# A change to a kernel

A Trainium2 kernel in raw Bass. Each change is traced through the code before it is run; then its result is given, and at the end why.

## The inputs

From the reference program:

~~~python
D_MODEL = 2048
BATCH = 1
SEQ = 256
DEPTH = 1
CHUNK = 64
Q_BLOCK = 128
FOX_HEADS = 8
FOX_HEAD_DIM = 128
FOX_WIDTH = FOX_HEADS * FOX_HEAD_DIM
HG_HEADS = 8
HG_KEY_DIM = 128
HG_VAL_DIM = 128
HG_KW = HG_HEADS * HG_KEY_DIM
HG_VW = HG_HEADS * HG_VAL_DIM
PEER_HEADS = 8
PEER_NKEYS = 128
PEER_EXPERTS = PEER_NKEYS * PEER_NKEYS
PEER_DKEY = 256
PEER_HALF = PEER_DKEY // 2
PEER_TOPK = 16
PEER_TOK_BLOCK = 128
EPS = 1e-6
SPLIT_SIZES = (FOX_WIDTH, FOX_WIDTH, FOX_WIDTH, FOX_HEADS,
               HG_KW, HG_KW, HG_VW, HG_VW,
               D_MODEL, D_MODEL)
N_IN = sum(SPLIT_SIZES)
kernel_name = "fox_hgrn2_peer_gated_hybrid"
_drawn_inputs = setup_inputs
def setup_inputs(seed: int = 0) -> dict:
    key = jax.random.key(seed)
    ks = jax.random.split(key, 16)
    f32 = jnp.float32
    nrm = lambda k, shape, s: (jax.random.normal(k, shape, f32) * s)
    return {
        "x": nrm(ks[0], (BATCH, SEQ, D_MODEL), 1.0),
        "norm1_g": 1.0 + nrm(ks[1], (DEPTH, D_MODEL), 0.02),
        "w_in": nrm(ks[2], (DEPTH, D_MODEL, N_IN), D_MODEL ** -0.5),
        "fox_f_bias": 2.0 + nrm(ks[3], (DEPTH, FOX_HEADS), 0.1),
        "hg_lb_logits": nrm(ks[4], (DEPTH + 1, HG_KW), 0.1),
        "hg_norm_g": 1.0 + nrm(ks[5], (DEPTH, HG_VW), 0.02),
        "w_a_up": nrm(ks[6], (DEPTH, FOX_WIDTH, D_MODEL), FOX_WIDTH ** -0.5),
        "w_b_up": nrm(ks[7], (DEPTH, HG_VW, D_MODEL), HG_VW ** -0.5),
        "w_o": nrm(ks[8], (DEPTH, D_MODEL, D_MODEL), D_MODEL ** -0.5),
        "norm2_g": 1.0 + nrm(ks[9], (DEPTH, D_MODEL), 0.02),
        "peer_wq": nrm(ks[10], (DEPTH, D_MODEL, PEER_HEADS * PEER_DKEY), D_MODEL ** -0.5),
        "peer_keys": nrm(ks[11], (DEPTH, PEER_HEADS, 2, PEER_NKEYS, PEER_HALF), PEER_HALF ** -0.5),
        "peer_u": nrm(ks[12], (DEPTH, PEER_EXPERTS, D_MODEL), D_MODEL ** -0.5),
        "peer_v": nrm(ks[13], (DEPTH, PEER_EXPERTS, D_MODEL), (PEER_HEADS * PEER_TOPK) ** -0.5),
        "norm_f_g": 1.0 + nrm(ks[14], (D_MODEL,), 0.02),
    }
def setup_inputs(seed=0):
    import zlib
    import numpy as np
    out = dict(_drawn_inputs(seed))
    spreads = {}
    factors = {'norm1_g': 4.518,
     'fox_f_bias': 3.882,
     'hg_lb_logits': 8.0,
     'hg_norm_g': 21.357,
     'norm2_g': 64.0,
     'norm_f_g': 7.763}
    for name, (base, spread) in spreads.items():
        noise = np.random.default_rng([zlib.crc32(name.encode()), seed]).standard_normal(out[name].shape)
        drawn = base * np.exp(spread * noise) if base else spread * noise
        out[name] = __import__('jax').numpy.asarray(drawn.astype(out[name].dtype))
    for name, factor in factors.items():
        out[name] = (out[name] * factor).astype(out[name].dtype)
    return out
~~~

## The kernel

This version passes the check below. Parts that the changes do not touch are left out, as marked.

~~~python
import numpy as np
import concourse.bass as bass
from concourse import mybir
from contextlib import ExitStack
P = 128
S = 256
NT = S // P
D = 2048
KD = D // P
H = 8
HW = H * P
GW = 512
# ... lines 13 to 15 left out
TOPK = 16
NSEL = H * TOPK
# ... lines 18 to 23 left out
G_HQF, G_HIG, G_FQK, G_FV, G_GA, G_AUP, G_GB, G_WO, G_WQ, G_END = 0, 4, 8, 12, 14, 18, 22, 30, 34, 38
# ... lines 25 to 27 left out
    return (HW if narrow else D) // P // UK
UNIT0 = [sum(units_of(i) for i in range(g)) for g in range(G_END + 1)]
# ... lines 30 to 45 stand in the diff
    uses = [("vectors", 0)] + [(f"h{n}", n % 2) for n in range(4)]
    for lv in range(MASKED):
# ... lines 48 to 50 left out
    for pair in range(4):
# ... lines 52 to 60 left out
def use_number(name):
    half, count = half_of(name), 0
    for other, h in USES:
# ... lines 64 to 69 stand in the diff
class Chain:
    def __init__(self, engine, sem):
        self.engine, self.sem, self.n, self.turn = engine, sem, 0, 0
    def link(self, instruction):
        self.n += 1
        instruction.then_inc(self.sem, 1)
        self.engine.wait_ge(self.sem, self.n + self.turn)
    def enter(self, i, links):
        self.turn, self.start, self.links = i * links, self.n, links
    def leave(self, turns):
        assert self.n - self.start == self.links, (self.n - self.start, self.links)
        self.n, self.turn = self.start + self.links * turns, 0
def build(nc, x, norm1_g, w_in, fox_f_bias, hg_lb_logits, hg_norm_g, w_a_up, w_b_up, w_o, norm2_g,
          peer_wq, peer_keys, peer_u, v_gather, v_dense, norm_f_g, out):
    fp32, u32, f32r = mybir.dt.float32, mybir.dt.uint32, mybir.dt.float32r
    ALU, ACT, AX = mybir.AluOpType, mybir.ActivationFunctionType, mybir.AxisListType
    ds = bass.ds
# ... lines 87 to 94 left out
    u_rows = peer_u.rearrange("l e d -> (l e) d")
    ctx = ExitStack()
    with ctx:
        def sb(name, shape, dt=fp32):
            return ctx.enter_context(nc.sbuf_tensor(name, shape, dt))
        def sem(name):
            return ctx.enter_context(nc.semaphore(name))
# ... lines 102 to 105 left out
        wff = sb("wff", [P, KD, H])
        wff_hi, wff_lo = sb("wff_hi", [P, KD, H], f32r), sb("wff_lo", [P, KD, H], f32r)
        ff_bias = sb("ff_bias", [H, 1])
        c_tok = sb("c_tok", [P, NT, H])
        lb = sb("lb", [P, 4, H])
# ... lines 111 to 119 stand in the diff
        def at(name, kib, shape, dt=fp32):
            return nc.alloc_sbuf_tensor_at(name, [P, *shape], dt, offset=arena_at + int(kib * 1024))
        X = at("X", 0, [NT, D])
        hT_hi = at("hT_hi", 16, [KD, S], f32r)
        hT_lo = at("hT_lo", 32, [KD, S], f32r)
        raw = at("raw", 48, [2, UK, GW])
        w_hi = at("w_hi", 64, [2, UK, GW], f32r)
        w_lo = at("w_lo", 80, [2, UK, GW], f32r)
        slots = at("slots", 32, [SLOTS, D])
        scores = at("scores", 16, [NT, 16, P])
        Z1 = at("Z1", 96, [16 * S])
        h2T_hi = at("h2T_hi", 96, [KD, S], f32r)
        N1 = at("N1", 112, [NT, D])
        ob_hi = at("ob_hi", 112, [H, S], f32r)
        ob_lo = at("ob_lo", 120, [H, S], f32r)
        Z2 = at("Z2", 128, [16 * S])
        h2T_lo = at("h2T_lo", 128, [KD, S], f32r)
        ya_hi = at("ya_hi", 128, [H, S], f32r)
# ... lines 138 to 140 left out
        T2 = at("T2", 168, [16 * S])
        A2 = at("A2", 184, [3 * HW])
        masks = at("masks", 196, [LEVELS, P])
        weight_of1 = at("weight_of1", 32, [P, P])
        weight_of = [[at(f"weight_of0_{q}", kib, [P // PIECES, P]) for q, kib in enumerate((16, 128, 144, 168))],
# ... lines 146 to 149 left out
        gain_f = at("gain_f", 16, [D])
        starts = [at(f"starts{n}", kib, [CW]) for n, kib in enumerate((123, 125.5, 195, 197.5, 165.5))]
        ff_room = at("ff_room", 200, [2 * KB])
        room = [0]
        def carve(name, *shape, dt=fp32):
# ... lines 155 to 161 stand in the diff
        spot = [0]
        def spare(name, *shape, dt=fp32):
# ... lines 164 to 166 left out
        topv, topf, topi = spare("topv", 16, TOPK), spare("topf", 16, TOPK), spare("topi", 16, TOPK, dt=u32)
        best = spare("best", NT, NSEL)
        expert = at("expert", 200, [NT, NSEL], u32)
        bpos, bposf, rest = spare("bpos", 3, NSEL, dt=u32), spare("bposf", 3, NSEL), spare("rest", 2 * P)
        ij = spare("ij", NT, 2, NSEL)
# ... lines 172 to 182 left out
        level = [T2[:, 0:8 * S], T2[:, 8 * S:16 * S]]
        hg_gain = T2[:, 0:HW]
        prob = T2[:, 2 * HW:2 * HW + 2 * 384].rearrange("p (a s) -> p a s", a=2)
        probT = T2[:, 3 * HW:3 * HW + 2 * 384].rearrange("p (a s) -> p a s", a=2)
        squares = T2[:, 0:4 * GW].rearrange("p (a n) -> p a n", n=GW)
        gain2 = T1[:, 0:D]
        cand, hot = T2[:, 0:2 * S], T2[:, 2 * S:4 * S]
        attn = A2[:, 0:2 * HW].rearrange("p (u s) -> p u s", s=P)
        attn_across = A2[:, 2 * HW:3 * HW].rearrange("p (h s) -> p h s", s=P)
        yaT = A2[:, 0:2 * HW].rearrange("p (h s) -> p h s", h=H)
        keys_sb = A2[:, 0:2 * HW].rearrange("p (u d) -> p u d", d=P)
        ff = T2[0:H, 0:4 * S].rearrange("p (n s) -> p n s", s=S)
        neg_c = ff_room[0:H, 0:S]
        iota_p = ff_room[:, S:S + P]
        acc = ctx.enter_context(nc.psum_tensor("acc", [P, 2, 2 * GW], fp32))
        scr = ctx.enter_context(nc.psum_tensor("scr", [P, 2, 2 * GW], fp32))
# ... lines 199 to 201 left out
        unit_done, group_done = sem("unit_done"), sem("group_done")
        acc_free = [sem("acc_free0"), sem("acc_free1")]
# ... lines 204 to 207 left out
        r_ready, h2_ready = sem("r_ready"), sem("h2_ready")
# ... lines 209 to 222 left out
        ga_ready, gb_ready, gb_used = sem("ga_ready"), sem("gb_ready"), sem("gb_used")
        merged_hi, merged_split = sem("merged_hi"), sem("merged_split")
        keys_in, gain2_in, gain_f_in, keys_copied, q_copied = sem("keys_in"), sem("gain2_in"), sem("gain_f_in"), sem("keys_copied"), sem("q_copied")
        h_used = sem("h_used")
        shifted, gate_exp, expert_ready = sem("shifted"), sem("gate_exp"), sem("expert_ready")
# ... lines 228 to 237 stand in the diff
        e_hi_ready, e_ready, v_hi_ready, v_ready, v_used = (
            sem("e_hi_ready"), sem("e_ready"), sem("v_hi_ready"), sem("v_ready"), sem("v_used"))
# ... lines 240 to 242 left out
        def _(sp):
# ... lines 244 to 247 left out
            def load(src, cols, m, u, wait=True):
                if wait:
                    sp.wait_ge(lo_ready, u - 1)
                    sp.sem_inc(granted_w, 1)
                sp.dma_start(raw[:, m % 2, :, :], src[:, m * UK:(m + 1) * UK, cols]).then_inc(raw_landed[m % 2], 16)
# ... lines 253 to 257 left out
            for m in range(4):
                load(w_in_d, slice(COL_HQ, COL_HQ + GW), m, m, wait=m >= 2)
            sp.dma_start(wff[:, :, :], w_in_d[:, :, COL_FF:COL_FF + H]).then_inc(small_in, 16)
# ... lines 261 to 292 left out
        def _(pool):
            g = nc.gpsimd
            steps = Chain(pool, pool_step)
# ... lines 296 to 323 left out
            for lv in range(LEVELS):
# ... lines 325 to 331 left out
                if lv < LEVELS - 2:
                    last = g.tensor_tensor(e_up, b_up, ref, ALU.subtract)
# ... lines 334 to 338 left out
                           ).then_inc(hg_gain_in, 16)
            pool.wait_ge(ya_split, 2)
# ... lines 341 to 376 stand in the diff
                    pool.wait_ge(v_used, 2 * P // PIECES)
                    pool.dma_start(gain_f[:, :], norm_f_g.rearrange("(l f) -> l f", l=1).partition_broadcast(P)
                                   .rearrange("q l f -> q (l f)")).then_inc(gain_f_in, 16)
                if s == CRING - 1:
                    pool.wait_ge(scattered, 2 + NT * P // SC)
                if s >= CRING:
                    pool.wait_ge(x_added, s - CRING + 1)
                pool.sem_inc(granted, 1)
# ... lines 385 to 388 left out
        def _(act):
            a = nc.scalar
            def hi(g, m, i=0, per=0):
# ... lines 392 to 395 left out
                a.activation(w_hi[:, m % 2, :, :], raw[:, m % 2, :, :], ACT.Copy).then_inc(hi_ready, 1)
# ... lines 397 to 400 left out
            a.activation(N1[:, 1, :], X[:, 1, :], ACT.Square, accum_out=stat[:, 0, 1:2]).then_inc(squared, 1)
# ... lines 402 to 404 left out
            def split_hi(name, to, ready):
                half = half_of(name)
                act.wait_ge(scr_ready[half], use_number(name))
                a.activation(to, scr[:, half, :].rearrange("p (k s) -> p k s", k=to.shape[1]),
                             ACT.Copy).then_inc(ready, 1)
# ... lines 410 to 463 left out
            def exps(pair):
                for n in range(4 * pair, 4 * pair + 4):
# ... lines 466 to 469 left out
                    a.activation(p, p, ACT.Exp, bias=fstat[:, 0, n:n + 1],
                                 accum_out=fstat[:, 1, n:n + 1]).then_inc(exp_ready, 1)
# ... lines 472 to 524 left out
            def square_x(n):
                act.wait_ge(normed, 4 + n + 1)
                for t in range(NT):
                    done = 1 + NT * n + t
                    act.wait_ge(squared, done)
                    a.activation(squares[:, done % 4, :], X[:, t, n * GW:(n + 1) * GW], ACT.Square,
                                 accum_out=stat[:, 5, 4 * t + n:4 * t + n + 1]).then_inc(squared, 1)
# ... lines 532 to 546 left out
            for t in range(NT):
                a.activation(N1[:, t, :], N1[:, t, :], ACT.Copy, scale=stat[:, 3, t:t + 1]).then_inc(h2_ready, 1)
            hi(G_WQ + 1, 2)
            hi(G_WQ + 1, 3)
# ... lines 551 to 602 stand in the diff
                    act.wait_ge(v_used, 4 * pair - 4)
                q, at0 = 2 * pair // (P // PIECES), 2 * pair % (P // PIECES)
                for t in range(NT):
                    last = a.activation(e_hi[:, pair % 2, t, :],
                                        weight_of[t][q][:, at0:at0 + 2, :].rearrange("p a s -> p (a s)"), ACT.Copy)
                last.then_inc(e_hi_ready, 1)
            high_e(0)
            for n in range(BLOCKS):
# ... lines 611 to 613 left out
                a.activation(v_hi[:, n % 2, :], v_raw[n % RAWS][:, :], ACT.Copy).then_inc(v_hi_ready, 1)
# ... lines 615 to 617 left out
            for n in range(NT):
                act.wait_ge(y_summed, n + 1)
                a.activation(junk, X[:, n, :], ACT.Square, accum_out=stat[:, 0, n:n + 1]).then_inc(squared, 1)
# ... lines 621 to 624 left out
        def _(dve):
# ... lines 626 to 632 stand in the diff
            def lo(g, m):
# ... lines 634 to 639 left out
            def inverse_root(n, width, count):
                m, root, r, s = (stat[:, k, 0:n] for k in (1, 2, 3, 4))
                v.tensor_scalar(m, stat[:, 0, 0:n], 1.0 / width, EPS, ALU.mult, ALU.add).then_inc(mean_ready, 1)
# ... lines 643 to 648 left out
            def lo_h(n, second=False):
                half = scratch(f"h2{n}" if second else f"h{n}")
                done, to_hi, to_lo = (4 + n + 1, h2T_hi, h2T_lo) if second else (n + 1, hT_hi, hT_lo)
                dve.wait_ge(h_hi_ready, done)
# ... lines 653 to 655 left out
                dve.wait_ge(h_ready, done)
                dve.sem_inc(scr_free[half], 1)
            half = scratch("vectors")
            link(v.tensor_copy(vecT[:, :], scr[:, half, 0:16]))
            dve.sem_inc(scr_free[half], 1)
# ... lines 661 to 686 left out
            def copy_group(g, to):
                dve.wait_ge(group_done, g + 1)
                src = acc[:, g % 2, :]
                if len(to.shape) == 3:
                    src = src.rearrange("p (t n) -> p t n", t=NT)
# ... lines 692 to 903 left out
            def times_ya(n):
                dve.wait_ge(group_done, G_AUP + n + 1)
                dve.wait_ge(ga_ready, n + 1)
                part = T1[:, n * 2 * GW:(n + 1) * 2 * GW]
# ... lines 908 to 941 left out
            def add_yb(n):
# ... lines 943 to 946 left out
                part = T1[:, n * 2 * GW:(n + 1) * 2 * GW]
# ... lines 948 to 976 left out
            def add_residual(n):
                dve.wait_ge(group_done, G_WO + n + 1)
                cols = slice(n * GW, (n + 1) * GW)
                part = X[:, :, cols]
                link(v.tensor_tensor(part, part, acc[:, n % 2, :].rearrange("p (t n) -> p t n", t=NT), ALU.add))
                dve.sem_inc(acc_free[n % 2], 1)
                dve.wait_ge(gain2_in, 16)
                v.tensor_tensor(N1[:, :, cols], part, gain2[:, cols].unsqueeze(1).to_broadcast([P, NT, GW]),
                                ALU.mult).then_inc(normed, 1)
# ... lines 986 to 1003 left out
            dve.sem_inc(r_ready, 1)
            def top16(values, src, indices):
                w = src.shape[1]
                link(v.max(values[:, 0:8], src))
                v.max_index(indices[:, 0:8], values[:, 0:8], src)
                link(v.match_replace(rest[:, 0:w], values[:, 0:8], src, -3.0e38))
                link(v.max(values[:, 8:16], rest[:, 0:w]))
# ... lines 1011 to 1042 stand in the diff
                dve.sem_inc(q_copied, 1)
            def copy_scores(n):
                half = scratch(f"score{n}")
                for t in range(NT):
                    link(v.tensor_scalar(scores[:, t, 4 * n:4 * n + 4, :],
# ... lines 1048 to 1057 stand in the diff
                copy_q(n - 1)
                lo(G_WQ + n, 2)
                copy_scores(n - 1)
                if n < 3:
                    top_keys(0, 2 * n - 2)
                lo(G_WQ + n, 3)
# ... lines 1064 to 1092 stand in the diff
                dve.wait_ge(gate_exp, t + 1)
# ... lines 1094 to 1106 stand in the diff
                dve.wait_ge(ij_landed, t + 1)
                v.tensor_copy(ijT[:, t, :, :], scr[:, 0, 0:2 * P].rearrange("p (c s) -> p c s", c=2)
                              ).then_inc(ij_ready, 1)
                dve.wait_ge(ij_ready, t + 1)
            def copy_gate(t):
                dve.wait_ge(gate_landed, t + 1)
# ... lines 1113 to 1141 stand in the diff
                for t in range(NT):
                    last = v.tensor_tensor(e_lo[:, pair % 2, t, :],
                                           weight_of[t][q][:, at0:at0 + 2, :].rearrange("p a s -> p (a s)"),
                                           e_hi[:, pair % 2, t, :].bitcast(fp32), ALU.subtract)
                last.then_inc(e_ready, 1)
            def add_start(s):
# ... lines 1148 to 1151 left out
                v.scalar_tensor_tensor(out=X[:, t, 0:CW], in0=starts[s % CRING][:, :], scalar=weight[:, t, k:k + 1],
                                       in1=X[:, t, 0:CW], op0=ALU.mult, op1=ALU.add).then_inc(x_added, 1)
# ... lines 1154 to 1164 left out
            dve.wait_ge(x_added, NT * NSEL)
            y = [acc[:, :, :].rearrange("p a n -> p (a n)"), scr[:, :, :].rearrange("p a n -> p (a n)")]
            dve.wait_ge(v_used, 2 * BLOCKS)
            for t in range(NT):
                v.tensor_tensor(X[:, t, CW:D], y[t][:, 0:DW], X[:, t, CW:D], ALU.add).then_inc(y_summed, 1)
# ... lines 1170 to 1172 left out
            for n in range(2 * NT):
                t, cols = n // 2, slice(n % 2 * D // 2, (n % 2 + 1) * D // 2)
                v.scalar_tensor_tensor(out=X[:, t, cols], in0=X[:, t, cols], scalar=stat[:, 3, t:t + 1],
                                       in1=gain_f[:, cols], op0=ALU.mult, op1=ALU.mult).then_inc(y_ready, 1)
        @block.tensor
        def _(pe):
            t_ = nc.tensor
            def enter(name):
                if use_number(name) > 1:
                    pe.wait_ge(scr_free[half_of(name)], use_number(name) - 1)
                return half_of(name)
            def done(name, last):
                last.then_inc(scr_ready[half_of(name)], 1)
            def transposed_unit(g, m, src, i=0, per=0):
# ... lines 1187 to 1191 left out
                for k in range(UK):
                    kk = m * UK + k
                    for f in range(FB):
                        to, cols = acc[:, g % 2, f * S:(f + 1) * S], slice(f * P, (f + 1) * P)
# ... lines 1196 to 1202 left out
            def natural_unit(g, m, src, i=0, per=0):
# ... lines 1204 to 1208 left out
                for k in range(UK):
                    kk = m * UK + k
                    for t in range(NT):
                        to, cols = acc[:, g % 2, t * GW:(t + 1) * GW], slice(t * P, (t + 1) * P)
# ... lines 1213 to 1306 left out
            def logits(pair):
                half = enter(f"qk{pair}")
                for b in range(2):
                    h = 2 * pair + b
                    for t in range(NT):
                        at0, width = b * GW + (0, P)[t], (t + 1) * P
                        to = scr[:, half, at0:at0 + width]
# ... lines 1314 to 1415 left out
            def turn_ij(t):
                if t:
                    pe.wait_ge(ij_ready, t)
                pe.wait_ge(expert_ready, 4 * t + 4)
                for c in range(2):
                    last = t_.transpose(scr[:, 0, c * P:(c + 1) * P], ij[:, t, c, :], ident[:, :])
                last.then_inc(ij_landed, 1)
# ... lines 1423 to 1451 stand in the diff
                e_cols = slice(n % 2 * P, (n % 2 + 1) * P)
                for c in range(2):
                    pe.wait_ge(v_ready, 2 * n + c + 1)
                    for t in range(NT):
                        flat = (acc, scr)[t][:, :, :].rearrange("p a n -> p (a n)")
                        eh, el = e_hi[:, n // 2 % 2, t, e_cols], e_lo[:, n // 2 % 2, t, e_cols]
                        for at0, end in VPIECES[c]:
                            to, cols = flat[:, at0:end], slice(at0, end)
# ... lines 1460 to 1484 left out
~~~

## The check

Each version is built for the chip and then run in the instruction-level simulator with its race detector on. The run must end, and the outputs must be finite and agree with the reference within bounds. A version can fail by a data race, a semaphore race, a deadlock, NaN or inf, wrong values, a read of memory that it has not written, or a refusal by the build. The simulator fills memory that was never written with NaN and refuses most reads of bytes that still belong to an earlier tile.

## Change 1, to the kernel above

~~~diff
--- before.py
+++ after.py
@@ -30,16 +30,20 @@
 LEVELS = 8
 MASKED = LEVELS - 1
 SLOTS = 8
-ROUNDS = H * TOPK // SLOTS
+GATHERS = NT * NSEL
+FOUR = 4
+GROUPS = GATHERS // FOUR
 SC = 4
 CW = 640
 DW = D - CW
 VHALF = (slice(0, 768), slice(768, DW))
 VPIECES = (((0, 512), (512, 768)), ((768, 1024), (1024, DW)))
 BLOCKS = P
+BATCHES = P // SC
 CRING = 5
 RAWS = 3
 PIECES = 4
+SPREAD_FROM, SPREAD_TWICE = 44, 52
 NEG = -1.0e30
 TANH_A, TANH_B = 0.7978845608028654, 0.044715
 def scratch_uses():
@@ -64,6 +68,12 @@
         count += h == half
         if other == name:
             return count
+def on_pool(q):
+    return q % FOUR == FOUR - 1 and q != GATHERS - 1
+def spread(g):
+    twice = 2 * max(0, g - SPREAD_TWICE)
+    first = max(0, min(g, SPREAD_TWICE) - SPREAD_FROM) + twice
+    return range(first, first + (g >= SPREAD_FROM) + (g >= SPREAD_TWICE))
 def halves(a, size):
     blocks = a.rearrange("p (n u h) -> p n u h", u=2, h=size // 2)
     return blocks[:, :, 0, :], blocks[:, :, 1, :]
@@ -111,9 +121,7 @@
         stat = sb("stat", [P, 6, 16])
         fstat = sb("fstat", [P, 3, 16])
         iota16 = sb("iota16", [P, TOPK])
-        stage = sb("stage", [P, 2, SLOTS], u32)
         gsum = sb("gsum", [P, 2, H])
-        ij_stage = sb("ij_stage", [P, 2, SC])
         KB = 256
         arena_at = (nc.sbuf_base + 31) // 32 * 32
         sb("arena", [P, 202 * KB])
@@ -155,7 +163,7 @@
             lo, room[0] = room[0], room[0] + int(np.prod(shape)) * 4
             assert room[0] <= 16 * 1024
             return nc.alloc_sbuf_tensor_at(name, [P, *shape], dt, offset=arena_at + 96 * 1024 + lo)
-        weight, gate, hid = carve("weight", NT, NSEL), carve("gate", NSEL), carve("hid", 3, NSEL)
+        weight, gate, hid = carve("weight", NT, NSEL), carve("gate", NSEL), carve("hid", 4, NSEL)
         ijT, gateT = carve("ijT", NT, 2, P), carve("gateT", NT, P)
         hot_a, hot_b = carve("hot_a", 2, SC, P), carve("hot_b", 2, SC, P)
         hot_a1 = at("hot_a1", 160, [4, SC, P])
@@ -228,10 +236,11 @@
         granted, granted_w = sem("granted"), sem("granted_w")
         row_landed = [sem(f"row_landed{j}") for j in range(SLOTS)]
         row_used = [sem(f"row_used{j}") for j in range(SLOTS)]
+        h2_rows, product_ready = sem("h2_rows"), sem("product_ready")
         tanh_in, tanh_ready, weight_ready = sem("tanh_in"), sem("tanh_ready"), sem("weight_ready")
         ij_landed, ij_ready, gate_landed, gateT_ready = sem("ij_landed"), sem("ij_ready"), sem("gate_landed"), sem("gateT_ready")
         a_dist, a_ready, b_hot_ready, hot_used, scattered = (
-            sem("a_dist"), [sem("a_ready0"), sem("a_ready1_even"), sem("a_ready1_odd")], sem("b_hot_ready"), sem("hot_used"), sem("scattered"))
+            sem("a_dist"), [sem("a_ready0"), sem("a_ready1_pool"), sem("a_ready1_dve"), sem("a_ready1_act")], sem("b_hot_ready"), sem("hot_used"), sem("scattered"))
         start_landed = [sem(f"start_landed{j}") for j in range(CRING)]
         x_added = sem("x_added")
         v_landed = [sem(f"v_landed{j}") for j in range(RAWS)]
@@ -341,36 +350,35 @@
             pool.dma_start(keys_sb, keys_d).then_inc(keys_in, 16)
             pool.wait_ge(merged_split, 4)
             pool.dma_start(gain2, norm2_g.partition_broadcast(P).rearrange("q l f -> q (l f)")).then_inc(gain2_in, 16)
-            for t in range(NT):
-                for pair in range(4):
-                    pool.wait_ge(expert_ready, 4 * t + pair + 1)
-                    first_round = t * ROUNDS + pair * ROUNDS // 4
-                    with pool.Fori(0, ROUNDS // 8) as i:
-                        steps.enter(i, 2)
-                        for side in range(2):
-                            steps.link(g.tensor_copy(stage[:, side, :], expert[:, t, ds(
-                                pair * NSEL // 4 + (2 * i + side) * SLOTS, SLOTS)]))
-                            for j in range(SLOTS):
-                                if t == 0 and pair == 0 and side == 0 and j == 2:
-                                    pool.wait_ge(group_done, G_END)
-                                pool.wait_ge(row_used[j], 1 + first_round + 2 * i + side)
-                                pool.sem_inc(granted, 1)
-                                pool.indirect_dma_start(
-                                    slots[:, j, :], None, u_rows,
-                                    bass.IndirectOffsetOnAxis(ap=stage[:, side, j:j + 1], axis=0)
-                                ).then_inc(row_landed[j], 16)
-                        steps.leave(ROUNDS // 8)
-            with pool.Fori(0, P // SC // 4) as i:
-                steps.enter(i, 2)
-                for side in range(2):
-                    pool.wait_ge(hot_used, P // SC - 1 + 2 * (2 * i + side))
-                    steps.link(g.tensor_copy(ij_stage[:, side, :], ijT[:, 1, 0, ds((2 * i + side) * 2 * SC, SC)]))
-                    pool.sem_inc(granted, 1)
-                    for c in range(SC):
-                        last = g.tensor_scalar(hot_a1[:, 2 * side, c, :], iota_p, ij_stage[:, side, c:c + 1], None,
-                                               ALU.is_equal)
-                    last.then_inc(a_ready[1], 1)
-                steps.leave(P // SC // 4)
+            def gather(q):
+                t, k, j = q // NSEL, q % NSEL, q % SLOTS
+                if k % (2 * TOPK) == 0:
+                    pool.wait_ge(expert_ready, q // (2 * TOPK) + 1)
+                if q == 2:
+                    pool.wait_ge(group_done, G_END)
+                if q >= SLOTS:
+                    pool.wait_ge(row_used[j], q // SLOTS)
+                pool.sem_inc(granted, 1)
+                pool.indirect_dma_start(slots[:, j, :], None, u_rows,
+                                        bass.IndirectOffsetOnAxis(ap=expert[:, t, k:k + 1], axis=0)
+                                        ).then_inc(row_landed[j], 16)
+            def product(q):
+                j = q % SLOTS
+                pool.wait_ge(row_landed[j], 16 * (q // SLOTS + 1))
+                g.tensor_tensor(slots[:, j, :], slots[:, j, :], N1[:, q // NSEL, :], ALU.mult).then_inc(product_ready, 1)
+            pool.wait_ge(h2_ready, NT)
+            for n in range(GROUPS):
+                for q in range(FOUR * n, FOUR * n + FOUR):
+                    gather(q)
+                if n:
+                    product(FOUR * n - 1)
+            for n in range(0, BATCHES, 2):
+                pool.wait_ge(hot_used, BATCHES + n - 1)
+                pool.sem_inc(granted, 1)
+                for c in range(SC):
+                    last = g.tensor_scalar(hot_a1[:, n % 4, c, :], iota_p, ijT[:, 1, 0, n * SC + c:n * SC + c + 1], None,
+                                           ALU.is_equal)
+                last.then_inc(a_ready[1], 1)
             pool.wait_ge(h_used, 2)
             for s in range(NT * NSEL):
                 if s == NSEL:
@@ -551,52 +559,67 @@
             with act.Fori(0, 2) as i:
                 for m in range(4):
                     hi(G_WQ + 2, m, i, 4)
-            def scatter_out(t, n, done, pieces):
-                act.wait_ge(hot_used, 2 + done + 1)
-                src = acc[:, n % 2, 0:SC * P].rearrange("p (s a) -> p s a", a=P)
+            def rows_to_psum(t):
+                act.wait_ge(h2_ready, NT)
                 if t:
-                    a.activation(weight_of1[:, :, ds(pieces, SC)].rearrange("p a s -> p s a"), src, ACT.Copy
+                    for q in range(NSEL - SLOTS, NSEL):
+                        if not on_pool(q):
+                            act.wait_ge(row_used[q % SLOTS], q // SLOTS + 1)
+                for half in range(2):
+                    if t == 0:
+                        act.wait_ge(acc_free[half], 1 + G_END // 2)
+                    a.activation(acc[:, half, :], N1[:, t, half * 2 * GW:(half + 1) * 2 * GW], ACT.Copy
+                                 ).then_inc(h2_rows, 1)
+            def sum_product(q):
+                act.wait_ge(product_ready, q // FOUR + 1)
+                row = slots[:, q % SLOTS, :]
+                a.activation(row, row, ACT.Copy, accum_out=hid[:, q // NSEL, q % NSEL:q % NSEL + 1]
+                             ).then_inc(row_used[q % SLOTS], 1)
+            def weight_curves(t):
+                act.wait_ge(shifted, t + 1)
+                a.activation(gate[:, :], gate[:, :], ACT.Exp).then_inc(gate_exp, 1)
+                act.wait_ge(tanh_in, t + 1)
+                a.activation(hid[:, 2, :], hid[:, 2, :], ACT.Tanh).then_inc(tanh_ready, 1)
+            def scatter_out(t, n):
+                act.wait_ge(hot_used, 2 + t * BATCHES + n + 1)
+                src = scr[:, n % 2, SC * P:2 * SC * P].rearrange("p (s a) -> p s a", a=P)
+                tokens = slice(n * SC, (n + 1) * SC)
+                if t:
+                    a.activation(weight_of1[:, :, tokens].rearrange("p a s -> p s a"), src, ACT.Copy
                                  ).then_inc(scattered, 1)
                     return
                 for q in range(PIECES):
                     w = P // PIECES
-                    to = weight_of[t][q][:, :, ds(pieces, SC)].rearrange("p a s -> p s a")
+                    to = weight_of[t][q][:, :, tokens].rearrange("p a s -> p s a")
                     last = a.activation(to, src[:, :, q * w:(q + 1) * w], ACT.Copy)
                 last.then_inc(scattered, 1)
-            def hot_first(t, side, n, made):
-                act.wait_ge(hot_used, P // SC - 1 + n if t else 1 + n)
-                to = (hot_a, hot_a1)[t]
+            def hot_first(t, n):
+                act.wait_ge(hot_used, BATCHES + n - 1 if t else 1 + n)
+                to = hot_a1[:, n % 4, :, :] if t else hot_a[:, n % 2, :, :]
                 for c in range(SC):
-                    last = a.activation(to[:, side, c, :], iota_p, ACT.Abs, scale=-1.0,
-                                        bias=ijT[:, t, 0, ds(n * SC + c, 1)])
+                    last = a.activation(to[:, c, :], iota_p, ACT.Abs, scale=-1.0,
+                                        bias=ijT[:, t, 0, n * SC + c:n * SC + c + 1])
                 last.then_inc(a_dist, 1)
-                act.wait_ge(a_dist, 1 + made)
-                a.activation(to[:, side, :, :], to[:, side, :, :], ACT.Relu, scale=-1.0,
-                             bias=1.0).then_inc(a_ready[2 * t], 1)
-            for t in range(NT):
-                act.wait_ge(shifted, t + 1)
-                a.activation(gate[:, :], gate[:, :], ACT.Exp).then_inc(gate_exp, 1)
-                act.wait_ge(tanh_in, t + 1)
-                a.activation(hid[:, 1, :], hid[:, 1, :], ACT.Tanh).then_inc(tanh_ready, 1)
-                if t == 0:
+                act.wait_ge(a_dist, BATCHES + n // 4 + 1 if t else n + 1)
+                a.activation(to, to, ACT.Relu, scale=-1.0, bias=1.0).then_inc(a_ready[3 if t else 0], 1)
+            rows_to_psum(0)
+            for i in range(GROUPS):
+                if i == GROUPS // 2 - 1:
+                    rows_to_psum(1)
+                if i < GROUPS - 1:
+                    sum_product(FOUR * i + FOUR - 1)
+                if i == GROUPS // 2 + 1:
+                    weight_curves(0)
                     act.wait_ge(ij_ready, 1)
-                    with act.Fori(0, P // SC // 4) as i:
-                        for k in range(4):
-                            n = 4 * i + k
-                            hot_first(0, k % 2, n, n)
-                            scatter_out(0, k, n, n * SC)
-            hot_first(1, 1, 1, P // SC)
-            def four_batches(i, last=False):
-                for k in range(4):
-                    n = 4 * i + k
-                    if k == 0:
-                        hot_first(1, 3, n + 3, P // SC + 1 + 2 * i)
-                    if k == 2 and not last:
-                        hot_first(1, 1, n + 3, P // SC + 2 + 2 * i)
-                    scatter_out(1, k % 2, P // SC + n, n * SC)
-            with act.Fori(0, P // SC // 4 - 1) as i:
-                four_batches(i)
-            four_batches(P // SC // 4 - 1, True)
+                for n in spread(i):
+                    hot_first(0, n)
+                    scatter_out(0, n)
+            weight_curves(1)
+            act.wait_ge(ij_ready, 2)
+            for n in range(BATCHES):
+                if n % 4 == 0:
+                    hot_first(1, n + 3)
+                scatter_out(1, n)
             act.wait_ge(scattered, 2 + NT * P // SC)
             def high_e(pair):
                 if pair >= 2:
@@ -626,7 +649,7 @@
             v = nc.vector
             steps = Chain(dve, dve_step)
             link = steps.link
-            for free in (*acc_free, *row_used, gb_used):
+            for free in (*acc_free, gb_used):
                 dve.sem_inc(free, 1)
             for free in (hot_used, scattered):
                 dve.sem_inc(free, 2)
@@ -1011,32 +1034,42 @@
                 link(v.max_index(indices[:, 8:16], values[:, 8:16], rest[:, 0:w]))
             def top_keys(t, u):
                 top16(topv[:, u, :], scores[:, t, u, :], topi[:, u, :])
-            def top_pairs(t, pair):
+            def select_part(t, pair, part):
                 us, hs = slice(4 * pair, 4 * pair + 4), slice(2 * pair, 2 * pair + 2)
-                link(v.tensor_copy(topf[:, us, :], topi[:, us, :]))
+                ks = slice(2 * pair * TOPK, 2 * (pair + 1) * TOPK)
                 tv = topv[:, us, :].rearrange("p (h c) k -> p h c k", c=2)
                 tf = topf[:, us, :].rearrange("p (h c) k -> p h c k", c=2)
-                cands = cand.rearrange("p (h i j) -> p h i j", i=TOPK, j=TOPK)
-                link(v.tensor_tensor(cands, tv[:, :, 0, :].unsqueeze(3).to_broadcast([P, 2, TOPK, TOPK]),
-                                     tv[:, :, 1, :].unsqueeze(2).to_broadcast([P, 2, TOPK, TOPK]), ALU.add))
-                ks = slice(2 * pair * TOPK, 2 * (pair + 1) * TOPK)
-                for h in range(2):
+                if part < 4:
+                    top_keys(t, 4 * pair + part)
+                if part == 4:
+                    link(v.tensor_copy(topf[:, us, :], topi[:, us, :]))
+                    cands = cand.rearrange("p (h i j) -> p h i j", i=TOPK, j=TOPK)
+                    link(v.tensor_tensor(cands, tv[:, :, 0, :].unsqueeze(3).to_broadcast([P, 2, TOPK, TOPK]),
+                                         tv[:, :, 1, :].unsqueeze(2).to_broadcast([P, 2, TOPK, TOPK]), ALU.add))
+                if part in (4, 5):
+                    h = part - 4
                     kh = slice((2 * pair + h) * TOPK, (2 * pair + h + 1) * TOPK)
                     top16(best[:, t, kh], cand[:, h * S:(h + 1) * S], bpos[:, 0, kh])
-                v.tensor_scalar(bpos[:, 1, ks], bpos[:, 0, ks], 4, None, ALU.logical_shift_right)
-                link(v.tensor_scalar(bpos[:, 2, ks], bpos[:, 0, ks], TOPK - 1, None, ALU.bitwise_and))
-                link(v.tensor_copy(bposf[:, 0:2, ks], bpos[:, 1:3, ks]))
-                hots = hot.rearrange("p (m i) -> p m i", i=TOPK)
-                hot4 = hot.rearrange("p (h m i) -> p h m i", m=TOPK, i=TOPK)
-                for c in range(2):
+                if part == 6:
+                    v.tensor_scalar(bpos[:, 1, ks], bpos[:, 0, ks], 4, None, ALU.logical_shift_right)
+                    link(v.tensor_scalar(bpos[:, 2, ks], bpos[:, 0, ks], TOPK - 1, None, ALU.bitwise_and))
+                    link(v.tensor_copy(bposf[:, 0:2, ks], bpos[:, 1:3, ks]))
+                if part in (6, 7):
+                    c = part - 6
+                    hots = hot.rearrange("p (m i) -> p m i", i=TOPK)
+                    hot4 = hot.rearrange("p (h m i) -> p h m i", m=TOPK, i=TOPK)
                     link(v.tensor_tensor(hots, bposf[:, c, ks].unsqueeze(2).to_broadcast([P, 2 * TOPK, TOPK]),
                                          iota16[:, :].unsqueeze(1).to_broadcast([P, 2 * TOPK, TOPK]), ALU.is_equal))
                     link(v.tensor_tensor(hot4, hot4, tf[:, :, c, :].unsqueeze(2).to_broadcast([P, 2, TOPK, TOPK]),
                                          ALU.mult))
                     link(v.tensor_reduce(ij[:, t, c, ks], hots, AX.X, ALU.add))
-                link(v.scalar_tensor_tensor(out=bposf[:, 2, ks], in0=ij[:, t, 0, ks], scalar=float(P),
-                                            in1=ij[:, t, 1, ks], op0=ALU.mult, op1=ALU.add))
-                v.tensor_copy(expert[:, t, ks], bposf[:, 2, ks]).then_inc(expert_ready, 1)
+                if part == 7:
+                    link(v.scalar_tensor_tensor(out=bposf[:, 2, ks], in0=ij[:, t, 0, ks], scalar=float(P),
+                                                in1=ij[:, t, 1, ks], op0=ALU.mult, op1=ALU.add))
+                    v.tensor_copy(expert[:, t, ks], bposf[:, 2, ks]).then_inc(expert_ready, 1)
+            def later_part(n):
+                pairs = n // 8 + 1
+                select_part(pairs // 4, pairs % 4, n % 8)
             def copy_q(n):
                 copy_group(G_WQ + n, T2[:, D + n % 2 * 2 * GW:D + (n % 2 + 1) * 2 * GW])
                 copied(G_WQ + n)
@@ -1048,10 +1081,6 @@
                                          scr[:, half, t * GW:(t + 1) * GW].rearrange("p (u n) -> p u n", n=P),
                                          stat[:, 3, t:t + 1], None, ALU.mult))
                 dve.sem_inc(scr_free[half], 1)
-            def select(t, pair):
-                for u in range(4 * pair, 4 * pair + 4):
-                    top_keys(t, u)
-                top_pairs(t, pair)
             for n in range(1, 4):
                 lo(G_WQ + n, 0)
                 lo(G_WQ + n, 1)
@@ -1064,29 +1093,38 @@
                 if n < 3:
                     top_keys(0, 2 * n - 1)
                 else:
-                    top_pairs(0, 0)
+                    for part in range(4, 8):
+                        select_part(0, 0, part)
             copy_q(3)
+            later_part(0)
+            later_part(1)
             copy_scores(3)
-            def hot_second(t, side, n):
-                dve.wait_ge(hot_used, t * P // SC + 1 + n)
+            later_part(2)
+            def hot_second(t, n):
+                dve.wait_ge(hot_used, t * BATCHES + 1 + n)
                 for c in range(SC):
-                    token = ds(n * SC + c, 1)
-                    last = v.tensor_scalar(hot_b[:, side, c, :], iota_p, ijT[:, t, 1, token], gateT[:, t, token],
+                    token = slice(n * SC + c, n * SC + c + 1)
+                    last = v.tensor_scalar(hot_b[:, n % 2, c, :], iota_p, ijT[:, t, 1, token], gateT[:, t, token],
                                            ALU.is_equal, ALU.mult)
                 last.then_inc(b_hot_ready, 1)
-            def dots(t, first, n, between=None):
-                with dve.Fori(0, n) as i:
-                    for j in range(SLOTS):
-                        if between is not None and j % 2 == 0:
-                            between(i, j // 2)
-                        dve.wait_ge(row_landed[j], (t * ROUNDS + first + 1 + i) * 16)
-                        v.scalar_tensor_tensor(out=slots[:, j, :], in0=slots[:, j, :], scalar=1.0, in1=N1[:, t, :],
-                                               op0=ALU.mult, op1=ALU.mult,
-                                               accum_out=hid[:, 0, ds((i + first) * SLOTS + j, 1)]
-                                               ).then_inc(row_used[j], 1)
+            def hot_first(n):
+                dve.wait_ge(hot_used, BATCHES + n - 1)
+                v.tensor_tensor(hot_a1[:, n % 4, :, :], iota_p.unsqueeze(1).to_broadcast([P, SC, P]),
+                                ijT[:, 1, 0, n * SC:(n + 1) * SC].unsqueeze(2).to_broadcast([P, SC, P]),
+                                ALU.is_equal).then_inc(a_ready[2], 1)
+            def dot(q):
+                t, k, j = q // NSEL, q % NSEL, q % SLOTS
+                row = N1[:, t, :]
+                if k >= 2:
+                    dve.wait_ge(h2_rows, 2 * t + 2)
+                    row = acc[:, :, :].rearrange("p a n -> p (a n)")
+                dve.wait_ge(row_landed[j], 16 * (q // SLOTS + 1))
+                v.scalar_tensor_tensor(out=slots[:, j, :], in0=slots[:, j, :], scalar=1.0, in1=row,
+                                       op0=ALU.mult, op1=ALU.mult, accum_out=hid[:, t, k:k + 1]
+                                       ).then_inc(row_used[j], 1)
             def weights(t):
                 for j in range(SLOTS):
-                    dve.wait_ge(row_used[j], 1 + (t + 1) * ROUNDS)
+                    dve.wait_ge(row_used[j], (t + 1) * NSEL // SLOTS)
                 g3 = gate[:, :].rearrange("p (h k) -> p h k", h=H)
                 b3 = best[:, t, :].rearrange("p (h k) -> p h k", h=H)
                 v.tensor_tensor(g3, b3, b3[:, :, 0:1].to_broadcast([P, H, TOPK]), ALU.subtract).then_inc(shifted, 1)
@@ -1094,13 +1132,13 @@
                 link(v.tensor_reduce(gsum[:, 0, :], g3, AX.X, ALU.add))
                 link(v.reciprocal(gsum[:, 1, :], gsum[:, 0, :]))
                 link(v.tensor_tensor(g3, g3, gsum[:, 1, :].unsqueeze(2).to_broadcast([P, H, TOPK]), ALU.mult))
-                z, w = hid[:, 0, :], hid[:, 1, :]
+                z, w = hid[:, t, :], hid[:, 2, :]
                 link(v.tensor_tensor(w, z, z, ALU.mult))
                 link(v.tensor_scalar(w, w, TANH_A * TANH_B, TANH_A, ALU.mult, ALU.add))
                 v.tensor_tensor(w, w, z, ALU.mult).then_inc(tanh_in, 1)
                 dve.wait_ge(tanh_ready, t + 1)
-                link(v.scalar_tensor_tensor(out=hid[:, 2, :], in0=w, scalar=1.0, in1=z, op0=ALU.add, op1=ALU.mult))
-                v.scalar_tensor_tensor(out=weight[:, t, :], in0=hid[:, 2, :], scalar=0.5, in1=gate[:, :],
+                link(v.scalar_tensor_tensor(out=hid[:, 3, :], in0=w, scalar=1.0, in1=z, op0=ALU.add, op1=ALU.mult))
+                v.scalar_tensor_tensor(out=weight[:, t, :], in0=hid[:, 3, :], scalar=0.5, in1=gate[:, :],
                                        op0=ALU.mult, op1=ALU.mult).then_inc(weight_ready, 1)
                 dve.wait_ge(weight_ready, t + 1)
             def copy_ij(t):
@@ -1113,29 +1151,30 @@
                 v.tensor_copy(gateT[:, t, :], scr[:, 1, 0:P]).then_inc(gateT_ready, 1)
                 dve.wait_ge(gateT_ready, t + 1)
             dve.wait_ge(h2_ready, NT)
-            for pair in range(4):
-                dots(0, pair * ROUNDS // 4, ROUNDS // 8)
-                select(*((0, pair + 1) if pair < 3 else (1, 0)))
-                dots(0, (2 * pair + 1) * ROUNDS // 8, ROUNDS // 8)
-            weights(0)
-            dve.sem_inc(h_used, 1)
-            dots(1, 0, 2)
-            copy_ij(0)
-            copy_gate(0)
-            select(1, 1)
-            dots(1, 2, 3)
-            select(1, 2)
-            dots(1, 5, 2)
-            select(1, 3)
-            dots(1, 7, 1)
-            copy_ij(1)
-            dots(1, 8, 8, lambda i, k: hot_second(0, k % 2, 4 * i + k))
+            for i in range(GROUPS):
+                for q in range(FOUR * i, FOUR * i + FOUR):
+                    if not on_pool(q):
+                        dot(q)
+                    if q % FOUR == 1 and i + 3 < 7 * 8:
+                        later_part(i + 3)
+                if i == GROUPS // 2 - 1:
+                    copy_ij(0)
+                if i == GROUPS // 2 + 1:
+                    weights(0)
+                    dve.sem_inc(h_used, 1)
+                if i == GROUPS // 2 + 2:
+                    copy_gate(0)
+                if i == 7 * 8:
+                    copy_ij(1)
+                for n in spread(i):
+                    hot_second(0, n)
             weights(1)
             dve.sem_inc(h_used, 1)
             copy_gate(1)
-            with dve.Fori(0, P // SC // 2) as i:
-                for k in range(2):
-                    hot_second(1, k, 2 * i + k)
+            for n in range(BATCHES):
+                if n % 4 == 1:
+                    hot_first(n)
+                hot_second(1, n)
             def low_e(pair):
                 dve.wait_ge(e_hi_ready, pair + 1)
                 q, at0 = 2 * pair // (P // PIECES), 2 * pair % (P // PIECES)
@@ -1423,29 +1462,28 @@
             def turn_gate(t):
                 pe.wait_ge(weight_ready, t + 1)
                 t_.transpose(scr[:, 1, 0:P], weight[:, t, :], ident[:, :]).then_inc(gate_landed, 1)
-            def scatter(t, side, n, half_n=0, place=0):
-                pe.wait_ge(scattered, t * P // SC + 1 + n)
-                pe.wait_ge(*((a_ready[1 + side], 1 + half_n) if t else (a_ready[0], 1 + n)))
-                pe.wait_ge(b_hot_ready, t * P // SC + 1 + n)
+            def scatter(t, n):
+                pe.wait_ge(scattered, t * BATCHES + 1 + n)
+                if t == 0:
+                    pe.wait_ge(a_ready[0], n + 1)
+                else:
+                    pe.wait_ge(a_ready[(1, 2, 1, 3)[n % 4]], n // 2 + 1 if n % 2 == 0 else n // 4 + 1)
+                pe.wait_ge(b_hot_ready, t * BATCHES + 1 + n)
                 for c in range(SC):
-                    last = t_.matmul(acc[:, side, c * P:(c + 1) * P], hot_b[:, side, c, :],
-                                     hot_a1[:, place, c, :] if t else hot_a[:, side, c, :],
+                    last = t_.matmul(scr[:, n % 2, (SC + c) * P:(SC + c + 1) * P], hot_b[:, n % 2, c, :],
+                                     hot_a1[:, n % 4, c, :] if t else hot_a[:, n % 2, c, :],
                                      start=True, stop=True)
                 last.then_inc(hot_used, 1)
             pe.wait_ge(scr_free[0], use_number("score2"))
             pe.wait_ge(scr_free[1], use_number("score3"))
-            pe.wait_ge(acc_free[0], 1 + G_END // 2)
-            pe.wait_ge(acc_free[1], 1 + G_END // 2)
             turn_ij(0)
             turn_gate(0)
             turn_ij(1)
-            with pe.Fori(0, P // SC // 2) as i:
-                for side in range(2):
-                    scatter(0, side, 2 * i + side)
+            for n in range(BATCHES):
+                scatter(0, n)
             turn_gate(1)
-            with pe.Fori(0, P // SC // 4) as i:
-                for k in range(4):
-                    scatter(1, k % 2, 4 * i + k, 2 * i + k // 2, k)
+            for n in range(BATCHES):
+                scatter(1, n)
             pe.wait_ge(scattered, 2 + NT * P // SC)
             for n in range(BLOCKS):
                 pe.wait_ge(e_ready, n // 2 + 1)
~~~

### Trace

1. The diff, in order.
- Constants: GATHERS = 256, GROUPS = 64, BATCHES = 32, SPREAD_FROM = 44, SPREAD_TWICE = 52.
- Helpers `on_pool` and `spread`.
- `stage` and `ij_stage` removed; `hid` grows from 3 to 4 rows.
- New semaphores `h2_rows` and `product_ready`; `a_ready` has four members.
- GpSimd: unrolled gathers indexed by `expert`, products in place in `slots`, every second batch of `hot_a1`.
- ScalarE: `rows_to_psum` into `acc`, `sum_product`, batches scattered during the dots, source moved from `acc` to `scr`.
- VectorE: `row_used` no longer primed; `select_part`/`later_part` spread over the groups; `dot`, `hot_first` and the group loop.
- TensorE: scatter output moved to `scr[:, n % 2, 512:1024]`; its `acc_free` waits removed.

2. Space for `hid`. The printed carves sum to weight 1024 + gate 512 + hid 2048 + ijT 2048 + gateT 1024 + hot_a 4096 + hot_b 4096 = 14848 bytes, against the 16384 of the assert. It fits.

3. Can the slot ring stall or be overwritten? `gather(q)` waits `row_used[j] >= q // SLOTS` for q >= 8. For q = 11 that is `row_used[3] >= 1`, given by `sum_product(3)`, which needs `product(3)`, issued at n = 1, before the gather at n = 2. In the middle, q = 131 needs 16 from slot 3: q = 3, 11, ..., 123, the last being ScalarE's i = 30. At the end, q = 255 needs 31 from slot 7, all from ScalarE; `on_pool(255)` is false, so VectorE gives the 32nd only after `row_landed[7] >= 512`. The two incrementers of slot 7 are therefore ordered. Products 3, 7, ..., 251 number 63, and ScalarE takes 63 through `i < GROUPS - 1`. The ring holds.

4. First touches. Gathers 0 and 1 fill 32 to 48 KiB and wait only on `expert_ready`, as before in effect. `q == 2` waits `group_done` for G_END before raw and the split weights are overwritten. Is `hid`, which shares 96 to 112 KiB with `h2T_hi`, written too early? VectorE has passed `copy_q(3)`, whose group wait is G_END, and `sum_product(3)` follows a gather behind that same wait. Closed.

5. `acc` as a copy of the rows. Each half waits `acc_free[half] >= 20`: one primed plus 19 groups. `rows_to_psum(1)` runs at i = 31 and waits `row_used >= 16` for slots 0, 1, 2, 4, 5 and 6, so `dot(126)` is done. Dots 128 and 129 read `N1`, and `dot(130)` waits `h2_rows >= 4`. ScalarE's wait at i = 31 needs gathers 124 to 126, whose own waits name q = 116 to 118. There is no cycle and no bank shared at once. VectorE's dot has only one tensor input in PSUM, which the Trainium skill's PSUM page allows.

6. `scr` banks. Each half is 4 KiB, two banks. `turn_ij` and `turn_gate` use columns 0 to 255, the first bank of a half; scatter uses columns 512 to 1023, the second. `scatter(t, n)` waits `scattered >= 32t + 1 + n` with 2 primed, so a bank is rewritten only after its ScalarE copy of batch n - 2. Clean.

7. `a_ready` in the second token half. For n = 0, 2, 4 the GpSimd semaphore is expected at 1, 2, 3; n = 1, 5 at 1, 2 from VectorE; n = 3, 7 at 1, 2 from ScalarE. Every other n agrees. Reuse of `hot_a1[n % 4]` waits `hot_used >= 31 + n`, which includes batch n - 4 of that half. Clean.

8. Selection timing. `later_part(0..2)` runs before the loop, and then `if q % FOUR == 1 and i + 3 < 7 * 8: later_part(i + 3)`. The first trip runs part 3; i = 28 runs part 31 and completes token half 1, pair 0; i = 52 runs part 55, the last. Pair 7 (t = 1, u = 12 to 15) takes parts 48 to 55, so `top_keys(1, 12..15)` runs at i = 45, 46, 47, 48. The gathers needing `expert_ready` 8 start at q = 224, so no deadlock arises here.

9. Batch timing. `spread(44)` = range(0, 1), `spread(45)` = range(1, 2), `spread(51)` = range(7, 8), `spread(52)` = range(8, 10), `spread(63)` = range(30, 32): 32 batches in all. Eight batches are therefore scheduled at i = 44 to 51, while pairs 6 and 7 of token half 1 are still being selected. Do the memories overlap?

10. The addresses. `scores = at("scores", 16, [NT, 16, P])` is 16 KiB, from 16 to 32. `weight_of0_q` stands at `(16, 128, 144, 168)`, each [32, 128] fp32 = 16 KiB. So `weight_of[0][0]` occupies exactly the bytes of `scores`. `T2` starts at 168, with `cand` and `hot` as its first 1024 floats, 168 to 172 KiB, inside `weight_of[0][3]`. `scatter_out(0, 0)` writes `weight_of[0][0][:, :, 0:4]`: element (a, s) is float 128a + s. `scores[:, 1, 12, :]` begins at float 2048 + 1536 = 3584 = 128 × 28. Columns 0 to 3 of every key row, u = 12 to 15 of token half 1 included, are overwritten by ScalarE.

11. Is there an order? `scatter_out(0, 0)` waits `hot_used >= 3`, which is `scatter(0, 0)`. That needs `a_ready[0] >= 1` and `b_hot_ready >= 1`, the latter from `hot_second(0, 0)` at the end of VectorE's i = 44, after part 47 only. VectorE then goes on to parts 48 and 49. Its waits are `row_landed`, `h2_rows >= 4`, its own chain, and `hot_used >= 1 + n`: 2 at i = 45, already primed, and 3 at i = 46, which follows the matmul but not ScalarE's copy. A dependence on the first `scattered` increment from ScalarE reaches VectorE through `scatter(0, 2)`, hence `hot_used >= 5` at n = 4, i = 48. The reads of `scores[:, 1, 12..14, :]` at i = 45 to 47 have no order against the write. Nor have `cand` and `hot`, written and read by parts 52 to 55, against `weight_of[0][3]`.

12. Did the earlier text guard this? There `select(1, 3)` stood before `dots(1, 8, 8, lambda ... hot_second(0, ...))`, so the first `b_hot_ready` followed every selection. The diff removes that order and moves none of `scores`, `T2` and `weight_of` within the arena.

13. Weighing. Ring, PSUM and semaphore counts close. The overlap in steps 9 to 11 stands on every schedule: ScalarE writes bytes that VectorE later reads as scores and candidates, without a wait. Even a lucky order would give wrong experts or a spoilt scatter table. Unordered accesses are met before the outputs are compared, so the forecast is a data race between `scatter_out(0, n)` and `later_part` on `scores` and `T2`.

Verdict before the run: it fails with a data race (chance of passing: 4 in 100).

### Result

The version deadlocked.

~~~text
DeadlockException: Deadlock detected!
simulate(): machine quiescent with 25 timeline(s) still parked — deadlock:
  core 0 I-15255: parked on SemWait { wait: SyncWait { sync_type: semaphore, id: 179, ant_name: Some("expert_ready"), wait_mode: sem_ge_imm, wait_value: Some(8), wait_reg: None }, receive_overhead_ns: 29 }
  core 0 I-2047: parked on SemWait { wait: SyncWait { sync_type: semaphore, id: 197, ant_name: Some("row_used7"), wait_mode: sem_ge_imm, wait_value: Some(23), wait_reg: None }, receive_overhead_ns: 8 }
  core 0 I-4482: parked on SemWait { wait: SyncWait { sync_type: semaphore, id: 213, ant_name: Some("hot_used"), wait_mode: sem_ge_imm, wait_value: Some(3), wait_reg: None }, receive_overhead_ns: 8 }
[cut]
~~~

## Trying a fix

The message, cut after three of 25 waits, shows a cycle. `expert_ready` >= 8 is TensorE's `turn_ij(1)`, which stands before `scatter(0, 0)`. `hot_used` >= 3 is what `scatter_out(0, 0)` needs at i = 44 on ScalarE and `hot_second(0, 2)` at i = 46 on VectorE; only that scatter raises it. `row_used7` >= 23 is `gather(191)`, held because ScalarE never reaches `sum_product(183)` at i = 45. VectorE gives the eighth `expert_ready` in part 55, at i = 52. The change's `SPREAD_FROM` = 44 starts batches too early. A repair has to start them after part 55. Moving `turn_ij(1)` behind the scatters would instead free `weight_of[0]` copies to overwrite `scores` and `cand` in use. Two batches per group from 52, three from 56, give 8 + 24 = 32.

~~~diff
--- before.py
+++ after.py
@@ -44,5 +44,5 @@
 RAWS = 3
 PIECES = 4
-SPREAD_FROM, SPREAD_TWICE = 44, 52
+SPREAD_FROM, SPREAD_THRICE = 52, 56
 NEG = -1.0e30
 TANH_A, TANH_B = 0.7978845608028654, 0.044715
@@ -72,7 +72,7 @@
     return q % FOUR == FOUR - 1 and q != GATHERS - 1
 def spread(g):
-    twice = 2 * max(0, g - SPREAD_TWICE)
-    first = max(0, min(g, SPREAD_TWICE) - SPREAD_FROM) + twice
-    return range(first, first + (g >= SPREAD_FROM) + (g >= SPREAD_TWICE))
+    thrice = 3 * max(0, g - SPREAD_THRICE)
+    first = 2 * max(0, min(g, SPREAD_THRICE) - SPREAD_FROM) + thrice
+    return range(first, first + 2 * (g >= SPREAD_FROM) + (g >= SPREAD_THRICE))
 def halves(a, size):
     blocks = a.rearrange("p (n u h) -> p n u h", u=2, h=size // 2)
~~~

At i = 52 part 55 precedes the first batch, so `turn_ij(1)` passes. ScalarE has then given `sum_product(199)`, which `gather(207)` needs. Within a group VectorE's batch n needs only scatter n - 2, so three per group form no cycle. The same `expert_ready` wait keeps the table copies behind selection, and `copy_ij(1)` at 56 precedes GpSimd's use. The risk is a race or an address clash elsewhere in the change that the deadlock hid, partly behind left-out lines. Chance of passing: 80 in 100.

The patched version passed the check.

The run confirms that batches begun at i = 52 avoid the cycle, with `scores` and `T2` left where they are; it was not made on a chip. The patch cures the fault. "A repair has to start them after part 55" is too strong: VectorE's batches 0 and 1 pass on the primed 2. `turn_ij(1)` could also move if these buffers had separate addresses. Given up is scattering during i = 44 to 51.

## Why change 1 failed

A wait holds everything behind it on its queue, and in the code TensorE's `turn_ij(1)` stands before every `scatter`. Before the change `select(1, 3)` preceded every `hot_second`, so the last `expert_ready` never depended on a scatter. A chip would hang too, since the cycle consists only of queue order and semaphore counts.

The trace in hindsight. Step 8 checked `expert_ready` 8 only for the gathers and closed with "no deadlock arises here". Its other waiter, `turn_ij(1)`, was never visited. Step 11 treated `hot_used >= 3` at i = 46 as satisfiable without reading what stands before `scatter(0, 0)` on TensorE. Step 3's "The ring holds" assumed that ScalarE keeps moving, and step 13's "Ring, PSUM and semaphore counts close" is false for the ring and the semaphores. Step 4's "wait only on `expert_ready`" leaves out the `pool.wait_ge(h2_ready, NT)` that stands before gather 0; this has no part in the failure.

Step 12 saw that selection used to precede every `hot_second`, but drew only the memory hazard from it.

The shared addresses of step 10 are real in the layout, but step 13's "on every schedule" is false: in the failing version `scatter_out(0, 0)` never gets past its wait, so its write is never reached. Step 11's "no order against the write" and step 13's "without a wait" are false too. The write waits for `scatter(0, 0)`, behind the `expert_ready >= 8` of `turn_ij(1)`, so it can only follow part 55 and every selection read. Step 13's claim that even a lucky order would give wrong experts or a spoilt scatter table therefore fails as well, and so does its forecast of a data race. The order that step 12 calls removed still holds for this write, through TensorE's queue. The patched version keeps the addresses and that queue order, and it passed with the race detector on.

To carry over. When a change interleaves a producer's work with a loop that was issued after it, list every waiter on each semaphore value that the producer gives. For each, check that nothing queued behind that wait is needed, directly or through another engine, before the producer reaches that value.
